# A change to a kernel

A Trainium2 kernel in raw Bass. Each change is traced through the code before it is run; then its result is given, and at the end why.

## The inputs

From the reference program:

~~~python
D_MODEL = 1024
BATCH = 1
SEQ = 256
DEPTH = 2
GRID_W = 64
CTX_LEN = 256
NORM_EPS = 1e-6
ROPE_BASE = 10000.0
Q_BLOCK = 128
MLA_HEADS = 6
MLA_Q_RANK = 256
MLA_KV_RANK = 128
MLA_NOPE = 64
MLA_ROPE = 32
MLA_V = 64
MLA_WIDTH = MLA_HEADS * MLA_V
MLA_SCALE = (MLA_NOPE + MLA_ROPE) ** -0.5
SWA_HEADS = 6
SWA_KV_HEADS = 2
SWA_REP = SWA_HEADS // SWA_KV_HEADS
SWA_HEAD_DIM = 64
SWA_WINDOW = 128
SWA_WIDTH = SWA_HEADS * SWA_HEAD_DIM
SWA_SCALE = SWA_HEAD_DIM ** -0.5
CONV_CH = 256
CONV_K = 3
MIX_WIDTH = MLA_WIDTH + SWA_WIDTH + CONV_CH
IN_SPLITS = (MLA_Q_RANK, MLA_KV_RANK, MLA_ROPE, SWA_WIDTH, SWA_KV_HEADS * SWA_HEAD_DIM, SWA_KV_HEADS * SWA_HEAD_DIM, CONV_CH, CONV_CH, CONV_CH)
IN_WIDTH = sum(IN_SPLITS)
N_EXPERTS = 16
EXPERT_FF = 512
EC_CAPACITY_FACTOR = 2
N_MOD = 6
HEAD_DIM = 64
N_HEADS = 4
MIX_WIDTH_2 = N_HEADS * HEAD_DIM
N_BRANCH = 4
MASK_VALUE = -1e30
SB_QBLOCK = 128
RWKV_DECAY_LORA = 64
RWKV_AAA_LORA = 64
RWKV_MV_LORA = 32
RWKV_GATE_LORA = 128
def setup_inputs(seed=0):
    out = dict(first_inputs(seed))
    for name, value in second_inputs(seed + 1).items():
        if name != "x":
            out[name + "_2"] = value
    return out
def setup_inputs(seed=0):
    import zlib
    import numpy as np
    out = dict(_drawn_inputs(seed))
    spreads = {}
    factors = {'norm1_g': 2.764,
     'mla_q_norm_g': 8.0,
     'mla_kv_norm_g': 8.0,
     'swa_sink': 64.0,
     'norm2_g': 3.036,
     'rwkv_k_k_2': 6.447,
     'rwkv_gn_w_2': 6.118,
     'rwkv_gn_b_2': 6.445,
     'rwkv_v0_2': 5.288,
     'hgrn_gn_g_2': 6.519,
     'norm2_g_2': 2.851,
     'final_g_2': 8.002}
    for name, (base, spread) in spreads.items():
        noise = np.random.default_rng([zlib.crc32(name.encode()), seed]).standard_normal(out[name].shape)
        drawn = base * np.exp(spread * noise) if base else spread * noise
        out[name] = jnp.asarray(drawn.astype(out[name].dtype))
    for name, factor in factors.items():
        out[name] = (out[name] * factor).astype(out[name].dtype)
    return out
~~~

## The kernel

This version passes the check below. Parts that the changes do not touch are left out, as marked.

~~~python
import numpy as np
import concourse.bass as bass
from concourse import mybir
from contextlib import ExitStack
F32 = mybir.dt.float32
U32 = mybir.dt.uint32
ALU = mybir.AluOpType
ACT = mybir.ActivationFunctionType
AX = mybir.AxisListType.X
P = 128
D = 1024
KD = D // P
S = 256
# ... lines 14 to 16 left out
L = 2
H1 = 6
NE, CAP, FF = 16, 32, 512
# ... lines 20 to 26 left out
def constants():
    cols, at, width = ([], []), {}, [0, 0]
    def put(name, a, first=False):
        a = np.asarray(a, np.float32)
        full = np.zeros((P, a.shape[1]), np.float32)
        full[:a.shape[0]] = a
        cols[first].append(full)
        at[name] = (first, width[first], a.shape[1])
        width[first] += a.shape[1]
# ... lines 36 to 49 left out
    put("seg", np.tile((i > 0)[None, :], (P, 4)))
# ... lines 51 to 70 left out
    put("cos_swa", np.tile(c, (4, 1)), True)
    put("sin_swa", np.tile(s, (4, 1)), True)
# ... lines 73 to 87 left out
    zero = np.concatenate([s, s, np.zeros((48, S))])
    put("cos_moba", np.concatenate([one, one]))
    put("sin_moba", np.concatenate([zero, zero]))
    put("rot_moba", rot(P, (0, 64), 8))
    e = np.zeros((32, 8, P), np.float32)
    for sg in range(8):
# ... lines 94 to 99 stand in the diff
CONST, CONST_AT, (N_BOTH, N_FIRST) = constants()
VECS = [
# ... lines 102 to 107 left out
class Book:
    def __init__(self):
# ... lines 110 to 127 stand in the diff
        return s, 1
# ... lines 129 to 135 stand in the diff
        kind, n = self.book.old.get(("join", self.engine, tag)) or ("chain", 0)
        return (self.sem(kind), n) if n else None
def program(nc, A, out, book, dbg=None, stop=None, RING=3):
    ctx = ExitStack()
    with ctx:
        def sb(name, n):
            return ctx.enter_context(nc.sbuf_tensor(name, [P, n], F32))
        def sem(name):
            return ctx.enter_context(nc.semaphore(name))
        tensor, scalar, vector = (Signals(n, nc, ctx, book) for n in ("tensor", "scalar", "vector"))
        loaded = [sem(f"slot_loaded_{i}") for i in range(RING)]
        const_loaded, small_loaded, stored = (sem(n) for n in ("const_loaded", "small_loaded", "stored"))
        V, SC, PE = nc.vector, nc.scalar, nc.tensor
# ... lines 149 to 153 left out
        mods = sb("mods", 2 * 96)[:, :].rearrange("p (l m s) -> p l m s", l=L, s=2)
        stat = sb("stat", 160)
# ... lines 156 to 161 left out
        AR1 = 16384
        n_first = N_FIRST + L * (2 * 576 + 768 + KD * NE + 12)
        AR = max(AR1 + n_first, 25096)
        arena = sb("arena", AR)
        o = AR1
        cst1 = arena[:, o:o + N_FIRST]
        o += N_FIRST
        uq = arena[:, o:o + L * 1152].rearrange("p (l k n) -> p l k n", l=L, k=2)
        o += L * 1152
        ukv = arena[:, o:o + L * 768].rearrange("p (l n) -> p l n", l=L)
        o += L * 768
# ... lines 173 to 178 stand in the diff
            return (cst1 if first else cst)[:, a:a + n]
        ident, ones = C("ident"), C("ones")
# ... lines 181 to 191 left out
        def mm(o, lhsT, rhs, k, n):
            return PE.matmul(o, lhsT, rhs, start=(k == 0), stop=(k == n - 1))
# ... lines 194 to 197 left out
        def take(pe, *key):
            if key[0] == "hgrn_scores":
                b = 6 + key[-1]
            else:
                b = turn[0] % rotating[0]
                turn[0] += 1
            if holder[b]:
                pe.wait_ge(*got(*holder[b]))
            holder[b] = key
            book.new[("bank",) + key] = b
            return banks[b]
        def bank(*key):
            return banks[book.old.get(("bank",) + key, 0)]
        def join(me, eng, tag):
            me.close(tag)
            for s in (tensor, scalar, vector):
                value = s.closed(tag)
                if value:
                    eng.wait_ge(*value)
        stream, used = [], {}
# ... lines 218 to 221 left out
        ADA_LATE = 12
# ... lines 223 to 256 left out
        def slot(n):
            src, k, w = stream[n]
            return ring[:, n % RING * SLOT:n % RING * SLOT + k * w].rearrange("p (k n) -> p k n", k=k)
        at = [0]
        def next_weights(pe):
            n = at[0]
            at[0] += 1
            pe.wait_ge(loaded[n % RING], 16 * (n // RING + 1))
            return slot(n)
        def chunk_read():
            book.new[("used", at[0] - 1)] = tensor.last
# ... lines 268 to 274 stand in the diff
                b = take(pe, "turned", s)
                PE.transpose(b[:, 0:n], stage[0:n, s, :], ident[0:n, 0:n]).then_inc(*tensor.mark("turned", s))
            b = take(pe, "sinks")
            mm(b[:, 0:12], ones[0:1, :], sink_row[:, 0:12], 0, 1).then_inc(*tensor.mark("sinks"))
            for s in range(2):
                for k in range(KD):
                    b = take(pe, "streams", s, k)
                    for j in range(2):
# ... lines 283 to 288 stand in the diff
                V.tensor_copy(dst, bank("turned", s)[:, 0:n]).then_inc(*vector.mark("turned", s))
            V.memset(sinkb, NEG).then_inc(*vector.mark("chain"))
            dve.wait_ge(*vector.now("chain"))
            dve.wait_ge(*tensor.at("sinks"))
            V.tensor_copy(sinkb[:, :, 6:12], bank("sinks")[:, 0:12].rearrange("p (l n) -> p l n", l=L))\
             .then_inc(*vector.mark("sinks"))
            for k in range(KD):
                dve.wait_ge(*tensor.at("streams", 0, k))
# ... lines 297 to 314 stand in the diff
                            vec[:, l * 48 + 4 * i:l * 48 + 4 * i + 4].unsqueeze(2).broadcast_to((P, 4, 2)), ALU.add)\
             .then_inc(*vector.mark("mods", l, i))
# ... lines 317 to 351 left out
        def project_tensor(pe, w, c0, n, T, key, parts=None):
# ... lines 353 to 356 left out
            last.then_inc(*tensor.mark(*key))
        def out_vector(dve, dst, src, *key):
            dve.wait_ge(*tensor.at(*key))
            V.tensor_copy(dst, src).then_inc(*vector.mark(*key))
        def out_scalar(act, dst, src, *key, func=ACT.Copy, **kw):
            act.wait_ge(*tensor.at(*key))
            SC.activation(dst, src, func, **kw).then_inc(*scalar.mark(*key))
        def rotate_tensor(pe, q, rot, K, key):
            b = take(pe, *key)
            mm(b[K, 0:S], rot, q, 0, 1).then_inc(*tensor.mark(*key))
# ... lines 367 to 372 left out
        def attend_tensor(pe, heads, prob, probT, tag, between=None):
            def scores(i):
                q, keys, nk = heads[i][0:3]
                for j in range(2):
                    b = take(pe, "scores", tag, i, j)
                    mm(b[:, 0:nk], q(j), keys, 0, 1).then_inc(*tensor.mark("scores", tag, i, j))
            def values(i):
                nk, vals, parts = heads[i][2:5]
                n = nk // P
                for j in range(2):
                    pe.wait_ge(*vector.at("probs", tag, i, j))
                    b = take(pe, "turned_probs", tag, i, j)
                    for k in range(n):
                        last = PE.transpose(b[:, k * P:(k + 1) * P], prob[i % 2][:, j, k * P:(k + 1) * P], ident)
                    last.then_inc(*tensor.mark("turned_probs", tag, i, j))
                b = take(pe, "attended", tag, i)
                for j in range(2):
                    pe.wait_ge(*got("turned_probs", tag, i, j))
                for k in range(n):
                    last = mm(b[parts, 0:S], vals(k), probT[i % 2][:, k, :], k, n)
                last.then_inc(*tensor.mark("attended", tag, i))
            for i in range(len(heads) + 1):
                if i < len(heads):
                    scores(i)
                if between:
                    between(i)
                if i:
                    values(i - 1)
        def attend_vector(dve, heads, prob, probT, tag, between=None):
            def stats(i):
                nk, mask, sink, scale = heads[i][2], heads[i][6], heads[i][7], heads[i][8]
                mx, nm, es = (stat[:, 32 + 8 * (i % 2) + 2 * n:34 + 8 * (i % 2) + 2 * n] for n in range(3))
# ... lines 405 to 437 left out
        def attend_scalar(act, heads, prob, probT, tag, between=None):
            def exps(i):
                nk, scale = heads[i][2], heads[i][8]
                nm, es, sm = (stat[:, 32 + 8 * (i % 2) + 2 * n:34 + 8 * (i % 2) + 2 * n] for n in (1, 2, 3))
                act.wait_ge(*vector.at("maxima", tag, i))
                if i >= 2:
                    act.wait_ge(*tensor.at("turned_probs", tag, i - 2, 1))
                for j in range(2):
                    SC.activation(prob[i % 2][:, j, 0:nk], bank("scores", tag, i, j)[:, 0:nk], ACT.Exp,
                                  bias=nm[:, j:j + 1], scale=scale, accum_out=sm[:, j:j + 1])\
                      .then_inc(*scalar.mark("scores", tag, i, j))
                SC.activation(es, es, ACT.Exp).then_inc(*scalar.mark("sink", tag, i))
            def outs(i):
                nk, parts, dst = heads[i][2], heads[i][4], heads[i][5]
                n = nk // P
                out_scalar(act, probT[i % 2][:, 0:n, 0:P],
                           bank("turned_probs", tag, i, 0)[:, 0:n * P].rearrange("p (k q) -> p k q", k=n),
                           "turned_probs", tag, i, 0)
                out_scalar(act, dst, bank("attended", tag, i)[parts, 0:S], "attended", tag, i)
            for i in range(len(heads) + 1):
                if i < len(heads):
                    exps(i)
                if between:
                    between(i)
                if i:
                    outs(i - 1)
        bcu, k96, cv = tiles(0, 6, 512), tiles(0, 6, 512), tiles(3072, 2, 512)
        swaq, kd, q96, vall = tiles(4096, 3, 512), tiles(5632, 2, 512), tiles(6656, 6, 512), tiles(9728, 4, 512)
        prob1 = [tiles(11776, 2, 512), tiles(12800, 2, 512)]
        probT1 = [tiles(13824, 4, 256), tiles(14848, 4, 256)]
# ... lines 468 to 481 left out
        def head_list(l, s):
            k0, nk = (0, T2) if s == 0 else (S, S)
            window = C("window").rearrange("p (a t) -> p a t", a=2)
            heads = []
            for hd in range(12):
                o = 64 * (hd % 2)
                parts = slice(o, o + 64)
                if hd < 6:
                    q = lambda j, hd=hd: q96[0:96, hd, s * S + j * P:s * S + j * P + P]
                    keys = k96[0:96, hd, k0:k0 + nk]
                    vals = lambda k, hd=hd: vall[:, k + 2 * s, 64 * hd:64 * hd + 64]
                else:
                    q = lambda j, hd=hd, parts=parts: swaq[parts, hd // 2 - 3, s * S + j * P:s * S + j * P + P]
                    keys = kd[parts, (hd - 6) // 3, k0:k0 + nk]
                    vals = lambda k, hd=hd: vall[:, k + 2 * s, 384 + 64 * ((hd - 6) // 3):448 + 64 * ((hd - 6) // 3)]
                heads.append((q, keys, nk, vals, parts, mix[parts, hd // 2, s * S:(s + 1) * S],
                              window if hd >= 6 and s == 0 else None, sinkb[:, l, hd:hd + 1],
                              MLA_SCALE if hd < 6 else HEAD_SCALE))
            return heads
        ROT_MLA = (C("rot_mla")[0:96, 0:96], C("cos_mla")[0:96, :], C("sin_mla")[0:96, :])
        def hybrid_tensor(pe, l):
# ... lines 503 to 514 left out
            last.then_inc(*tensor.mark("values", l))
            for g in range(2):
                b = take(pe, "keys", l, g)
                mm(b[:, :], C(f"dup{g}"), swak[:, 0, :], 0, 1).then_inc(*tensor.mark("keys", l, g))
                b = take(pe, "keys_rot", l, g)
                mm(b[:, 0:S], C(f"duprot{g}"), swak[:, 0, 0:S], 0, 1).then_inc(*tensor.mark("keys_rot", l, g))
# ... lines 521 to 529 left out
            pe.wait_ge(*vector.at("latent", l, "q"))
            for i in range(H1):
# ... lines 532 to 534 left out
                last.then_inc(*tensor.mark("q96", l, i))
            pe.wait_ge(*vector.at("latent", l, "kv"))
            for i in range(H1):
                b = take(pe, "k96", l, i)
                mm(b[LO, :], ukv[:, l, 128 * i:128 * i + 64], ckv[:, 0, :], 0, 1).then_inc(*tensor.mark("k96", l, i))
# ... lines 540 to 542 left out
                mm(b[:, 0:384], ckv[:, 0, j * P:(j + 1) * P], wv, 0, 1).then_inc(*tensor.mark("v_mla", l, j))
            for i in range(H1):
# ... lines 545 to 552 stand in the diff
                join(tensor, pe, ("ctx_done", l))
            for i in range(2):
                w = next_weights(pe)
# ... lines 556 to 562 left out
        def hybrid_vector(dve, l):
            TQ = T2 if l < L - 1 else S
            NS = TQ // S
# ... lines 566 to 591 left out
            for g in range(2):
                a, r = bank("keys", l, g), bank("keys_rot", l, g)
                dve.wait_ge(*tensor.at("keys", l, g))
                link(dve, V.tensor_tensor(kd[:, g, 0:S], a[:, 0:S], C("cos_swa"), ALU.mult))
                V.tensor_copy(kd[:, g, S:T2], a[:, S:T2]).then_inc(*vector.mark("keys", l, g))
# ... lines 597 to 602 left out
            for name, src, n, T, gname in (("q", cq, 2, TQ, "mla_q_norm_g"), ("kv", ckv, 1, T2, "mla_kv_norm_g")):
# ... lines 604 to 607 left out
                for i in range(n):
                    V.scalar_tensor_tensor(src[:, i, 0:T], src[:, i, 0:T], vc(gname, n * l + i), rstd[:, 0:T],
                                           ALU.mult, ALU.mult).then_inc(*vector.mark("latent", l, name))
                dve.wait_ge(*vector.now("latent"))
            for i in range(0, H1, 2):
                out_vector(dve, q96[0:96, i, 0:TQ], bank("q96", l, i)[0:96, 0:TQ], "q96", l, i)
            for i in range(0, H1, 2):
                out_vector(dve, k96[LO, i, :], bank("k96", l, i)[LO, :], "k96", l, i)
            for j in range(0, 4, 2):
                out_vector(dve, vall[:, j, 0:384], bank("v_mla", l, j)[:, 0:384], "v_mla", l, j)
            for i in range(H1):
                dve.wait_ge(*got("q96", l, i))
# ... lines 620 to 626 stand in the diff
                join(vector, dve, ("ctx_done", l))
            for d in range(KD):
                dve.wait_ge(*tensor.at("out", l, d))
                for s in range(NS):
                    xs = x[:, d, s * S:(s + 1) * S]
                    V.scalar_tensor_tensor(xs, bank("out", l, d)[:, s * S:(s + 1) * S], mods[:, l, 16 + d, s:s + 1], xs,
                                           ALU.mult, ALU.add).then_inc(*vector.mark("out", l, d))
            join(vector, dve, ("mixed", l))
        def hybrid_scalar(act, l):
# ... lines 636 to 650 left out
            for i in range(1, H1, 2):
                out_scalar(act, k96[LO, i, :], bank("k96", l, i)[LO, :], "k96", l, i)
            for j in range(1, 4, 2):
                out_scalar(act, vall[:, j, 0:384], bank("v_mla", l, j)[:, 0:384], "v_mla", l, j)
            act.wait_ge(*vector.at("rot", l, "kr"))
# ... lines 656 to 662 stand in the diff
                attend_scalar(act, head_list(l, 1), prob1, probT1, ("ctx", l))
                join(scalar, act, ("ctx_done", l))
            join(scalar, act, ("mixed", l))
        xg = arena[:, 0:8192].rearrange("p (k e c) -> p k e c", k=KD, e=NE)
        htok = arena[:, 8192:12288].rearrange("p (j d) -> p j d", j=4)
        sel = arena[:, 12288:14336].rearrange("p (s j e c) -> p s j e c", s=2, j=2, e=NE)
        aff = arena[:, 14336:14400].rearrange("p (j s e) -> p j s e", j=2, s=2)
        posT = arena[:, 14400:14464].rearrange("p (j s e) -> p j s e", j=2, s=2)
        affT, work, pos = (arena[0:32, 14464 + 256 * i:14720 + 256 * i] for i in range(3))
# ... lines 672 to 681 stand in the diff
            T, CS = NS * S, NS * CAP
            norm_tensor(pe, T, ("n2", l))
# ... lines 684 to 691 left out
            for j in range(2 * NS):
                for half in range(2):
# ... lines 694 to 696 left out
                    last.then_inc(*tensor.mark("htok", l, j, half))
            pe.wait_ge(*vector.at("aff", l))
# ... lines 699 to 701 left out
            last.then_inc(*tensor.mark("affT", l))
            pe.wait_ge(*vector.at("pos", l))
# ... lines 704 to 706 left out
            last.then_inc(*tensor.mark("posT", l))
            pe.wait_ge(*scalar.at("htok", l, 2 * NS - 1, 1))
            for s in range(NS):
                pe.wait_ge(*vector.at("sel", l, s, 1))
                for k in range(KD):
# ... lines 712 to 714 left out
                    last.then_inc(*tensor.mark("xg", l, s, k))
            for s in range(NS):
                for g in range(4):
                    sp = C("spread")[0:32, (4 * s + g) * P:(4 * s + g + 1) * P]
                    b = take(pe, "slot_of", l, s, g)
                    mm(b[:, 0:S], sp, pos, 0, 1).then_inc(*tensor.mark("slot_of", l, s, g))
                    b = take(pe, "weight_of", l, s, g)
                    mm(b[:, 0:S], sp, affT, 0, 1).then_inc(*tensor.mark("weight_of", l, s, g))
            join(tensor, pe, ("gathered", l))
            n0 = expert_chunk[l]
            assert at[0] == n0
# ... lines 726 to 749 stand in the diff
            for b in range(8):
                holder[b] = None
            for s in range(NS):
                for d in range(KD):
                    b = take(pe, "scattered", l, s, d)
                    for g in range(4):
                        last = mm(b[:, 0:S], yst[:, s, g, d * P:(d + 1) * P], scat[:, s, g, :], g, 4)
                    last.then_inc(*tensor.mark("scattered", l, s, d))
            join(tensor, pe, ("moe", l))
        def moe_vector(dve, l):
            NS = 2 if l < L - 1 else 1
            CS = NS * CAP
# ... lines 762 to 774 left out
            for s in range(NS):
# ... lines 776 to 779 left out
                V.tensor_tensor(a, a, mx[:, :, s:s + 1].broadcast_to((P, 2, NE)), ALU.mult).then_inc(*vector.mark("aff", l))
            dve.wait_ge(*tensor.at("affT", l))
            V.tensor_copy(affT, bank("affT", l)[0:32, 0:S]).then_inc(*vector.mark("chain"))
            V.tensor_copy(work, bank("affT", l)[0:32, 0:S]).then_inc(*vector.mark("affT", l))
            dve.wait_ge(*vector.now("affT"))
# ... lines 785 to 789 left out
            V.tensor_tensor(pos, pos, work, ALU.mult).then_inc(*vector.mark("pos", l))
            out_vector(dve, posT.rearrange("p j s e -> p (j s e)"), bank("posT", l)[:, 0:64], "posT", l)
            dve.wait_ge(*vector.now("posT"))
            for s in range(NS):
                for j in range(2):
                    V.tensor_tensor(sel[:, s, j], posT[:, j, s, :].unsqueeze(2).broadcast_to((P, NE, CAP)),
                                    C("slots").unsqueeze(1).broadcast_to((P, NE, CAP)), ALU.is_equal)\
                     .then_inc(*vector.mark("sel", l, s, j))
# ... lines 798 to 801 left out
            dve.wait_ge(*tensor.at("xg", l, NS - 1, KD - 1))
# ... lines 803 to 811 left out
            join(vector, dve, ("gathered", l))
# ... lines 813 to 827 stand in the diff
                    dve.wait_ge(*tensor.at("scattered", l, s, d))
                    xs = x[:, d, s * S:(s + 1) * S]
                    V.scalar_tensor_tensor(xs, bank("scattered", l, s, d)[:, 0:S], mods[:, l, 40 + d, s:s + 1], xs,
                                           ALU.mult, ALU.add).then_inc(*vector.mark("scattered", l, s, d))
            join(vector, dve, ("moe", l))
        def moe_scalar(act, l):
            NS = 2 if l < L - 1 else 1
            CS = NS * CAP
            norm_scalar(act, NS * S, ("n2", l))
            for s in range(NS):
                a = aff[:, :, s, :]
                act.wait_ge(vector.sem("router"), book.old.get(("vector", "shifted", l, s), 1))
# ... lines 840 to 843 left out
            for s in range(NS):
                for k in range(1, KD, 2):
                    out_scalar(act, xg[:, k, :, s * CAP:(s + 1) * CAP],
                               bank("xg", l, s, k)[:, :].rearrange("p (e c) -> p e c", e=NE), "xg", l, s, k)
            join(scalar, act, ("gathered", l))
            with act.Fori(0, NE // 4) as g:
# ... lines 850 to 864 stand in the diff
            a = arena[:, o:o + n]
            o += n
# ... lines 867 to 870 left out
        ys = [chan() for _ in range(4)]
# ... lines 872 to 882 left out
        NT, AkT, RbT, RkT, Tm, TT, Xm = (place(1024) for _ in range(7))
# ... lines 884 to 890 left out
        def turn_tensor(pe, src, *key):
# ... lines 892 to 895 left out
            last.then_inc(*tensor.mark(*key))
        def halves(b):
            return b[:, :].rearrange("p (j c) -> p j c", j=2)
        def head_sum_tensor(pe, src, *key):
            b = take(pe, *key)
            mm(b[:, :], C("heads"), src, 0, 1).then_inc(*tensor.mark(*key))
# ... lines 902 to 953 left out
        def moba_heads():
            causal = C("causal").rearrange("p (a t) -> p a t", a=2)
            heads = []
# ... lines 957 to 1043 left out
        def hgrn_vector(dve, l):
# ... lines 1045 to 1071 left out
            for lev in range(LEVELS + 1):
                n = 2 ** (lev + 1)
                half = n // 2
# ... lines 1075 to 1130 left out
        def rwkv_tensor(pe, l):
            W = rwkv_buffers()
# ... lines 1133 to 1140 left out
                last.then_inc(*tensor.mark("lora", l, dst))
# ... lines 1142 to 1145 left out
                last.then_inc(*tensor.mark("vmix1", l))
# ... lines 1147 to 1150 left out
                last.then_inc(*tensor.mark("vmix2", l))
# ... lines 1152 to 1196 left out
                    last.then_inc(*tensor.mark("dT", l, lev, par))
# ... lines 1198 to 1201 left out
                    last.then_inc(*tensor.mark("dTT", l, lev, par))
# ... lines 1203 to 1216 left out
                last.then_inc(*tensor.mark("W", l, j))
# ... lines 1218 to 1222 left out
                last.then_inc(*tensor.mark("SA", l, j))
# ... lines 1224 to 1247 left out
        def rwkv_vector(dve, l):
            W = rwkv_buffers()
            ld, av, gv, kk, Bc, rt, at_, bt, kt = (W[n] for n in ("ld", "av", "gv", "kk", "B", "rt", "at", "bt", "kt"))
# ... lines 1251 to 1293 left out
            V.tensor_tensor(ld, rt, ld, ALU.subtract).then_inc(*vector.mark("exponents", l))
            yield
            dve.wait_ge(*tensor.at("bonus", l))
            V.tensor_tensor(av, halves(bank("bonus", l)), v_, ALU.mult).then_inc(*vector.mark("bonus", l))
# ... lines 1298 to 1301 left out
            V.tensor_tensor(kt, kt, k_, ALU.mult).then_inc(*vector.mark("decayed", l))
# ... lines 1303 to 1306 left out
                V.tensor_scalar(kx[:, c, :], kt[:, c, 0:P], endx[:, c:c + 1], None, ALU.mult).then_inc(*vector.mark("moved", l))
# ... lines 1308 to 1332 left out
                    dve.wait_ge(*tensor.at("dTT", l, lev, par))
                    V.tensor_tensor(Tm[:, hs], Tm[:, hs], bank("dT", l, lev, par)[:, :], ALU.add).then_inc(*vector.mark("dT", l, lev, par))
                    V.tensor_tensor(TT[:, hs], TT[:, hs], bank("dTT", l, lev, par)[:, :], ALU.add).then_inc(*vector.mark("dTT", l, lev, par))
# ... lines 1336 to 1356 left out
        def rwkv_scalar(act, l):
            W = rwkv_buffers()
# ... lines 1359 to 1363 left out
                act.wait_ge(*tensor.at("lora", l, dst))
# ... lines 1365 to 1372 left out
                act.wait_ge(*tensor.at("vmix2", l))
# ... lines 1374 to 1410 left out
        Wm, SA = Xm[:, 0:512].rearrange("p (j c) -> p j c", j=2), Xm[:, 512:1024].rearrange("p (j c) -> p j c", j=2)
# ... lines 1412 to 1576 left out
        def ffn_scalar(act, l):
            norm_scalar(act, S, ("m2", l))
            for f in range(0, NF, 2):
                act.wait_ge(*tensor.at("ffn_gate", l, f))
                SC.activation(hid[:, f:f + 2, :], halves(bank("ffn_gate", l, f)), ACT.Silu).then_inc(*scalar.mark("ffn_gate", l, f))
# ... lines 1582 to 1614 left out
        late_loaded = sem("late_loaded")
        if dbg: dstored = sem("dstored")
# ... lines 1617 to 1623 left out
        def debug(me, eng, name):
            if dbg is not None and name in dbg:
                join(me, eng, ("debug", name))
                eng.wait_ge(dstored, 16 * (1 + list(dbg).index(name)))
        with nc.Block() as block:
            @block.tensor
            def _(pe):
                turn[0], at[0] = 0, 0
                pe.wait_ge(const_loaded, 16)
                pe.wait_ge(small_loaded, 16 * len(small_list))
# ... lines 1634 to 1639 stand in the diff
                for l in range(L):
                    hybrid_tensor(pe, l)
                    if l == 0: debug(tensor, pe, "xa")
                    moe_tensor(pe, l)
                    if l == 0: debug(tensor, pe, "x0")
# ... lines 1645 to 1653 left out
                for j in range(2):
                    for half in range(2):
                        pe.wait_ge(*vector.at("normed", "final2", 4 * half + 3))
# ... lines 1657 to 1659 left out
                        last.then_inc(*tensor.mark("tokens", j, half))
            @block.vector
            def _(dve):
# ... lines 1663 to 1684 left out
                    out_vector(dve, otok[:, j, 0:512], bank("tokens", j, 0)[:, :], "tokens", j, 0)
            @block.scalar
# ... lines 1687 to 1692 stand in the diff
                    if l == 0: debug(scalar, act, "xa")
                    moe_scalar(act, l)
                    if l == 0: debug(scalar, act, "x0")
# ... lines 1696 to 1703 left out
                for j in range(2):
                    out_scalar(act, otok[:, j, 512:1024], bank("tokens", j, 1)[:, :], "tokens", j, 1)
            @block.sync
            def _(sp):
# ... lines 1708 to 1714 stand in the diff
                if dbg:
                    for i, nm in enumerate(dbg):
                        for s in (tensor, scalar, vector):
                            val = s.closed(("debug", nm))
                            if val: pass
                n = RING
                ecs = {expert_chunk[l]: l for l in range(L)}
                while n < len(stream):
                    m = n - RING
                    if m in ecs:
                        l = ecs[m]
# ... lines 1726 to 1735 stand in the diff
                                    step(g, q, c)
                                    qq, cc = q + (c + RING) // 3, (c + RING) % 3
                                    src = sources[cc].rearrange("e (k p) n -> p e k n", p=P)[:, bass.ds(4 * g + qq, 1)]
                                    later = m + 3 * q + c + RING
                                    sp.dma_start(slot(later), src.rearrange("p e k n -> p (e k) n"))\
# ... lines 1741 to 1750 left out
                    n += 1
                sp.wait_ge(*vector.at("tokens", 1, 0))
# ... lines 1753 to 1768 stand in the diff
        "rwkv_g2_2", "rwkv_k_k_2", "rwkv_k_a_2", "rwkv_r_k_2", "rwkv_gn_w_2", "rwkv_gn_b_2", "rwkv_v0_2",
        "rwkv_v1_2", "rwkv_v2_2", "hgrn_lb_logits_2", "hgrn_gn_g_2", "w_branch_2", "w_out_2", "norm2_g_2",
        "w_ffn_gate_2", "w_ffn_up_2", "w_ffn_down_2", "final_g_2"]
def kernel(**inputs):
# ... lines 1773 to 1776 left out
    book = Book()
    for _ in range(2):
# ... lines 1779 to 1786 left out
~~~

## The check

Each version is built for the chip and then run in the instruction-level simulator with its race detector on. The run must end, and the outputs must be finite and agree with the reference within bounds. A version can fail by a data race, a semaphore race, a deadlock, NaN or inf, wrong values, a read of memory that it has not written, or a refusal by the build. The simulator fills memory that was never written with NaN and refuses most reads of bytes that still belong to an earlier tile. The race detector takes semaphore waits and drains, with what follows from them, as order. Queue order serves between TensorE's matmuls and transposes, except in the row-tile case below; on another engine it does not order a compute instruction's write after an earlier compute instruction's read, whatever the distance. It also counts as data races, when nothing orders them, two engines on one PSUM bank and 32-partition quadrant, reads included; two matmuls from different row tiles of one tiling mode into one bank and quadrant; and two Pool instructions in which different Q7 cores both read or both write the same 16 partitions, the cores being counted from each operand's start partition. A wait on an engine's compute instruction covers its earlier compute instructions. Most reads of SBUF or PSUM bytes last written under another tensor's name are refused, padding included.

## Change 1, to the kernel above

~~~diff
--- before.py
+++ after.py
@@ -94,6 +94,7 @@
         for p in range(P):
             e[(sg // 4) * 16 + (sg % 4) * 4 + p // CAP, sg, p] = 1.0
     put("spread", e.reshape(32, -1), True)
+    put("pick", (i[:, None] % 32 == np.arange(2)[None, :]))
     put("slot", (i % CAP + 1)[:, None], True)
     put("slots", np.tile(np.arange(1, CAP + 1)[None, :], (P, 1)), True)
     return np.concatenate(cols[0] + cols[1], 1), at, width
@@ -110,18 +111,27 @@
         self.old, self.new = {}, {}
     def turn(self):
         self.old, self.new = self.new, {}
+FAMILY = {w: family for family, words in {
+    "routing": ("aff", "affT", "pos", "posT", "sel", "xg", "htok"), "scatter": ("slot", "weight", "scattered"),
+    "heads": ("q96", "k96", "v", "keys", "values", "latent"), "lora": ("vmix1", "vmix2"),
+    "solve": ("NT", "dT", "dTT", "level"), "state": ("W", "SA"),
+    "decays": ("bonus", "rk", "moved", "decayed", "exponents", "exponentials"), "turned": ("streams", "sinks", "cond"),
+}.items() for w in words}
+def family(kind):
+    word = kind.split("_")[0]
+    return FAMILY.get(word, word)
 class Signals:
     def __init__(self, engine, nc, ctx, book):
         self.engine, self.nc, self.ctx, self.book, self.sems, self.n = engine, nc, ctx, book, {}, {}
         self.last = None
     def sem(self, kind):
-        kind = kind.split("_")[0]
+        kind = family(kind)
         if kind not in self.sems:
             self.sems[kind] = self.ctx.enter_context(self.nc.semaphore(f"{self.engine}_{kind}"))
             self.n[kind] = 0
         return self.sems[kind]
     def mark(self, *key):
-        s, kind = self.sem(key[0]), key[0].split("_")[0]
+        s, kind = self.sem(key[0]), family(key[0])
         self.n[kind] += 1
         self.book.new[(self.engine,) + key] = self.n[kind]
         self.last = (kind, self.n[kind])
@@ -129,7 +139,7 @@
     def at(self, *key):
         return self.sem(key[0]), self.book.old.get((self.engine,) + key, 1)
     def now(self, kind):
-        return self.sem(kind), self.n[kind.split("_")[0]]
+        return self.sem(kind), self.n[family(kind)]
     def close(self, tag):
         self.book.new[("join", self.engine, tag)] = self.last
     def closed(self, tag):
@@ -173,6 +183,10 @@
         rtr = arena[:, o:o + L * 128].rearrange("p (l k e) -> p l k e", l=L, k=KD)
         o += L * 128
         sinkb = arena[:, o:o + L * 12].rearrange("p (l n) -> p l n", l=L)
+        o += L * 12
+        cond32 = arena[:, o:o + 32 * KD].rearrange("p (k n) -> p k n", k=KD)
+        cond_rows = arena[:, AR1 - 512:AR1]
+        assert o + 32 * KD <= AR
         banks = [ctx.enter_context(nc.psum_tensor(f"bank{i}", [P, 512], F32)) for i in range(8)]
         def C(name):
             first, a, n = CONST_AT[name]
@@ -268,7 +282,6 @@
         stage = arena[:, 0:384].rearrange("p (s c) -> p s c", c=P)
         xtok = arena[:, 512:512 + 4096].rearrange("p (s j d) -> p s j d", s=2, j=2)
         sink_row = stat[0:1, 128:152]
-        cond = stat[:, 80:96].rearrange("p (s k) -> p s k", s=2)
         TURNS = ((0, P), (1, rows - P), (2, 16))
         def start_tensor(pe):
             for s, n in TURNS:
@@ -283,6 +296,7 @@
                         last = PE.transpose(b[:, j * P:(j + 1) * P], xtok[:, s, j, k * P:(k + 1) * P], ident)
                     last.then_inc(*tensor.mark("streams", s, k))
         def start_vector(dve):
+            V.memset(cond32, 0.0).then_inc(*vector.mark("turned_cond"))
             for s, n in TURNS:
                 dve.wait_ge(*tensor.at("turned", s))
                 dst = vec[:, s * P:s * P + n] if s < 2 else stat[:, 64:80]
@@ -297,18 +311,29 @@
                 V.tensor_copy(x[:, k, 0:S], bank("streams", 0, k)[:, 0:S]).then_inc(*vector.mark("streams", 0, k))
         def start_scalar(act):
             act.wait_ge(*vector.at("turned", 2))
-            SC.activation(stat[:, 80:96], stat[:, 64:80], ACT.Silu).then_inc(*scalar.mark("cond"))
+            act.wait_ge(*vector.at("turned_cond"))
+            SC.activation(cond32[:, :, 0:2], stat[:, 64:80].rearrange("p (s k) -> p k s", s=2), ACT.Silu).then_inc(*scalar.mark("cond"))
             for k in range(KD):
                 act.wait_ge(*tensor.at("streams", 1, k))
                 SC.activation(x[:, k, S:T2], bank("streams", 1, k)[:, 0:S], ACT.Copy).then_inc(*scalar.mark("streams", 1, k))
+        def rows_tensor(pe, l, i):
+            w = next_weights(pe)
+            b = take(pe, "mods_rows", l, i)
+            for k in range(KD):
+                g = k % 4
+                last = mm(b[32 * g:32 * g + 32, :], cond32[:, k, :], w[:, k, :], k // 4, KD // 4)
+            last.then_inc(*tensor.mark("mods_rows", l, i))
+            chunk_read()
+        def rows_scalar(act, l, i):
+            if (l, i) != (0, 0):
+                act.wait_ge(*tensor.at("mods", *((l, i - 1) if i else (l - 1, 11))))
+            out_scalar(act, cond_rows, bank("mods_rows", l, i)[:, :], "mods_rows", l, i)
         def ada_tensor(pe, l, i):
-            w = next_weights(pe)
+            pe.wait_ge(*scalar.at("mods_rows", l, i))
             b = take(pe, "mods", l, i)
             for m in range(4):
-                for k in range(KD):
-                    last = mm(b[:, 2 * m:2 * m + 2], w[:, k, m * P:(m + 1) * P], cond[:, :, k], k, KD)
+                last = mm(b[:, 2 * m:2 * m + 2], cond_rows[:, m * P:(m + 1) * P], C("pick"), 0, 1)
             last.then_inc(*tensor.mark("mods", l, i))
-            chunk_read()
         def ada_vector(dve, l, i):
             dve.wait_ge(*tensor.at("mods", l, i))
             V.tensor_tensor(mods[:, l, 4 * i:4 * i + 4, :], bank("mods", l, i)[:, 0:8].rearrange("p (m s) -> p m s", s=2),
@@ -545,8 +570,12 @@
                 pe.wait_ge(*got("q96", l, i))
                 rotate_tensor(pe, q96[0:96, i, 0:S], ROT_MLA[0], slice(0, 96), ("rot", l, "q", i))
             join(tensor, pe, ("heads", l))
-            attend_tensor(pe, head_list(l, 0), prob1, probT1, ("lat", l),
-                          lambda i: ada_tensor(pe, 1, i) if l == 0 and i < ADA_LATE else None)
+            def ada(i):
+                if l == 0 and i:
+                    ada_tensor(pe, 1, i - 1)
+                if l == 0 and i < ADA_LATE:
+                    rows_tensor(pe, 1, i)
+            attend_tensor(pe, head_list(l, 0), prob1, probT1, ("lat", l), ada)
             join(tensor, pe, ("lat_done", l))
             if l < L - 1:
                 attend_tensor(pe, head_list(l, 1), prob1, probT1, ("ctx", l))
@@ -620,7 +649,7 @@
                 rotate_vector(dve, q96[0:96, i, 0:S], ROT_MLA[1], ROT_MLA[2], slice(0, 96), ("rot", l, "q", i))
             join(vector, dve, ("heads", l))
             attend_vector(dve, head_list(l, 0), prob1, probT1, ("lat", l),
-                          lambda i: ada_vector(dve, 1, i) if l == 0 and i < ADA_LATE else None)
+                          lambda i: ada_vector(dve, 1, i - 1) if l == 0 and i else None)
             join(vector, dve, ("lat_done", l))
             if l < L - 1:
                 attend_vector(dve, head_list(l, 1), prob1, probT1, ("ctx", l))
@@ -656,7 +685,8 @@
             for i in range(H1):
                 SC.activation(k96[HI, i, :], krb[HI, 0, :], ACT.Copy).then_inc(*scalar.mark("chain"))
             join(scalar, act, ("heads", l))
-            attend_scalar(act, head_list(l, 0), prob1, probT1, ("lat", l))
+            attend_scalar(act, head_list(l, 0), prob1, probT1, ("lat", l),
+                          lambda i: rows_scalar(act, 1, i) if l == 0 and i < ADA_LATE else None)
             SC.activation(mix[:, 6:8, 0:TQ], cv[:, :, 0:TQ], ACT.Copy).then_inc(*scalar.mark("chain"))
             join(scalar, act, ("lat_done", l))
             if l < L - 1:
@@ -672,10 +702,11 @@
         m8 = arena[0:32, 15232:15240]
         scat = h[:, 0:4, :].rearrange("p a b -> p (a b)").rearrange("p (s g t) -> p s g t", s=2, g=4)
         yst = arena[:, 8192:16384].rearrange("p (s g d) -> p s g d", s=2, g=4)
-        hid1 = h[:, 4:5, :].rearrange("p a b -> p (a b)").rearrange("p (i f c) -> p i f c", i=2, f=4)
-        GB, UB, YB = (0, 4), (1, 5), ((2, 3), (6, 7))
-        gate_made, up_made, half_made = sem("gate_made"), sem("up_made"), sem("half_made")
-        silu_done, hid_done = sem("silu_done"), sem("hid_done")
+        hid1, hidT = h[:, 4, :].rearrange("p (i f) -> p i f", i=2), h[:, 5, :].rearrange("p (i b n) -> p i b n", i=2, b=2)
+        xe = h[:, 6:8, :].rearrange("p i (k c) -> p i k c", k=KD)
+        GB, UB, YB, TB = (0, 4), (1, 5), (2, 6), (3, 7)
+        xe_ready, gate_made, up_made, down_made = sem("xe_ready"), sem("gate_made"), sem("up_made"), sem("down_made")
+        silu_done, hid_done, turned_made, turned_out = sem("silu_done"), sem("hid_done"), sem("turned_made"), sem("turned_out")
         half_out = sem("half_out_scalar"), sem("half_out_vector")
         def moe_tensor(pe, l):
             NS = 2 if l < L - 1 else 1
@@ -726,24 +757,30 @@
             with pe.Fori(0, NE // 4) as g:
                 for q in range(4):
                     e = NE * l + q
+                    pe.wait_ge(xe_ready, e + 1 + 4 * g)
+                    pe.wait_ge(hid_done, max(e - 1, 0) + 4 * g)
                     for c, (B, made) in enumerate(((GB, gate_made), (UB, up_made))):
                         n = n0 + 3 * q + c
                         pe.wait_ge(loaded[n % RING], 16 * (n // RING + 1) + (16 * 12 // RING) * g)
-                        if c == 0:
-                            pe.wait_ge(hid_done, max(e - 1, 0) + 4 * g)
-                        for f in range(4):
-                            for k in range(KD):
-                                last = mm(banks[B[q % 2]][:, 64 * f:64 * f + CS], slot(n)[:, k, f * P:(f + 1) * P],
-                                          xg[:, k, bass.ds(4 * g + q, 1), 0:CS].rearrange("p e c -> p (e c)"), k, KD)
+                        for k in range(KD):
+                            for hf_ in range(2):
+                                last = mm(banks[B[q % 2]][64 * hf_:64 * hf_ + 64, 0:256], xe[:, q % 2, k, :],
+                                          slot(n)[:, k, hf_ * 256:(hf_ + 1) * 256], k, KD)
                         last.then_inc(made, 1)
+                    pe.wait_ge(hid_done, e + 1 + 4 * g)
+                    for b in range(2):
+                        last = PE.transpose(banks[TB[q % 2]][:, b * P:(b + 1) * P], hid1[:, q % 2, b * P:(b + 1) * P], ident)
+                    last.then_inc(turned_made, 1)
                     n = n0 + 3 * q + 2
                     pe.wait_ge(loaded[n % RING], 16 * (n // RING + 1) + (16 * 12 // RING) * g)
-                    pe.wait_ge(hid_done, e + 1 + 4 * g)
+                    pe.wait_ge(turned_out, e + 1 + 4 * g)
                     for half in range(2):
                         pe.wait_ge(half_out[half], max(e - 1, 0) + 4 * g)
-                        for f in range(4):
-                            last = mm(banks[YB[q % 2][half]][0:CS, :], hid1[:, q % 2, f, 0:CS], slot(n)[:, f, half * 512:(half + 1) * 512], f, 4)
-                        last.then_inc(half_made, 1)
+                    for f in range(4):
+                        for half in range(2):
+                            last = mm(banks[YB[q % 2]][64 * half:64 * half + 64, :], hidT[:, q % 2, f % 2, 64 * (f // 2):64 * (f // 2) + 64],
+                                      slot(n)[:, f, half * 512:(half + 1) * 512], f, 4)
+                    last.then_inc(down_made, 1)
             at[0] += 3 * NE
             for i in range(2):
                 pe.wait_ge(half_out[i], NE * (l + 1))
@@ -813,15 +850,16 @@
             with dve.Fori(0, NE // 4) as g:
                 for q in range(4):
                     e = NE * l + q
-                    hd = hid1[:, q % 2, :, 0:CS]
-                    uv = banks[UB[q % 2]][:, 0:256].rearrange("p (f c) -> p f c", f=4)[:, :, 0:CS]
                     dve.wait_ge(silu_done, e + 1 + 4 * g)
                     dve.wait_ge(up_made, e + 1 + 4 * g)
-                    V.tensor_tensor(hd, hd, uv, ALU.mult).then_inc(hid_done, 1)
-                    dve.wait_ge(half_made, 2 * e + 2 + 8 * g)
+                    V.tensor_tensor(hid1[:, q % 2], hid1[:, q % 2], banks[UB[q % 2]][:, 0:256], ALU.mult).then_inc(hid_done, 1)
+                    dve.wait_ge(turned_made, e + 1 + 4 * g)
+                    dve.wait_ge(down_made, max(e - 1, 0) + 4 * g)
+                    V.tensor_copy(hidT[:, q % 2].rearrange("p b n -> p (b n)"), banks[TB[q % 2]][:, 0:256]).then_inc(turned_out, 1)
+                    dve.wait_ge(down_made, e + 1 + 4 * g)
                     for s in range(NS):
                         ins = V.tensor_copy(yst[32 * q:32 * q + 32, s, bass.ds(g, 1), 512:1024].rearrange("p g d -> p (g d)"),
-                                            banks[YB[q % 2][1]][s * CAP:(s + 1) * CAP, :])
+                                            banks[YB[q % 2]][64 + s * CAP:64 + (s + 1) * CAP, :])
                     ins.then_inc(half_out[1], 1)
             for s in range(NS):
                 for d in range(KD):
@@ -850,15 +888,28 @@
                 for q in range(4):
                     e = NE * l + q
                     act.wait_ge(gate_made, e + 1 + 4 * g)
-                    act.wait_ge(half_made, max(2 * e - 2, 0) + 8 * g)
-                    gv = banks[GB[q % 2]][:, 0:256].rearrange("p (f c) -> p f c", f=4)[:, :, 0:CS]
-                    SC.activation(hid1[:, q % 2, :, 0:CS], gv, ACT.Silu).then_inc(silu_done, 1)
-                    act.wait_ge(half_made, 2 * e + 1 + 8 * g)
+                    act.wait_ge(turned_made, max(e - 1, 0) + 4 * g)
+                    SC.activation(hid1[:, q % 2], banks[GB[q % 2]][:, 0:256], ACT.Silu).then_inc(silu_done, 1)
+                    act.wait_ge(down_made, e + 1 + 4 * g)
                     for s in range(NS):
                         ins = SC.activation(yst[32 * q:32 * q + 32, s, bass.ds(g, 1), 0:512].rearrange("p g d -> p (g d)"),
-                                            banks[YB[q % 2][0]][s * CAP:(s + 1) * CAP, :], ACT.Copy)
+                                            banks[YB[q % 2]][s * CAP:(s + 1) * CAP, :], ACT.Copy)
                     ins.then_inc(half_out[0], 1)
             join(scalar, act, ("moe", l))
+        def moe_pool(pool, l):
+            n = (2 if l < L - 1 else 1) * CAP
+            for s in (tensor, scalar, vector):
+                value = s.closed(("gathered", l))
+                if value:
+                    pool.wait_ge(*value)
+            if n < 2 * CAP:
+                nc.gpsimd.memset(xe[:, :, :, n:2 * CAP], 0.0)
+            with pool.Fori(0, NE // 4) as g:
+                for q in range(4):
+                    e = NE * l + q
+                    pool.wait_ge(up_made, max(e - 1, 0) + 4 * g)
+                    nc.gpsimd.tensor_copy(xe[:, q % 2, :, 0:n], xg[:, :, bass.ds(4 * g + q, 1), 0:n].rearrange("p k e c -> p k (e c)"))\
+                      .then_inc(xe_ready, 1)
         o = 0
         def place(n):
             nonlocal o
@@ -1634,6 +1685,7 @@
                 start_tensor(pe)
                 pe.wait_ge(*scalar.at("cond"))
                 for i in range(12):
+                    rows_tensor(pe, 0, i)
                     ada_tensor(pe, 0, i)
                 pe.wait_ge(late_loaded, 16 * (1 + len(late_list)))
                 join(tensor, pe, "start")
@@ -1687,6 +1739,8 @@
             def _(act):
                 loads_scalar(act)
                 start_scalar(act)
+                for i in range(12):
+                    rows_scalar(act, 0, i)
                 join(scalar, act, "start")
                 for l in range(L):
                     hybrid_scalar(act, l)
@@ -1708,7 +1762,7 @@
                 def load(n):
                     sp.dma_start(slot(n), stream[n][0]).then_inc(loaded[n % RING], 16)
                 def wait_used(n):
-                    kind, v = book.old.get(("used", n)) or ("mods", 1)
+                    kind, v = book.old.get(("used", n)) or ("mods_rows", 1)
                     sp.wait_ge(tensor.sem(kind), v)
                 for n in range(RING):
                     load(n)
@@ -1726,10 +1780,7 @@
                         sources = [A[w][l] for w in ("exp_w_gate", "exp_w_up", "exp_w_down")]
                         def step(g, q, c):
                             e = NE * l + q
-                            if c == 2:
-                                sp.wait_ge(half_made, 2 * e + 2 + 8 * g)
-                            else:
-                                sp.wait_ge((gate_made, up_made)[c], e + 1 + 4 * g)
+                            sp.wait_ge((gate_made, up_made, down_made)[c], e + 1 + 4 * g)
                         with sp.Fori(0, NE // 4 - 1) as g:
                             for q in range(4):
                                 for c in range(3):
@@ -1753,16 +1804,21 @@
                 sp.wait_ge(*scalar.at("tokens", 1, 1))
                 sp.dma_start(out[0].rearrange("(j p) d -> p j d", p=P), otok).then_inc(stored, 16)
                 sp.wait_ge(stored, 16)
+            def dstore(pool, nm):
+                views = {"xa": x, "x0": x, "y_sb": ys[0], "y_moba": ys[2], "y_hgrn": ys[3], "y_rwkv": ys[1]}
+                for s in (tensor, scalar, vector):
+                    val = s.closed(("debug", nm))
+                    if val: pool.wait_ge(*val)
+                pool.dma_start(dbg[nm], views[nm]).then_inc(dstored, 16)
+                pool.wait_ge(dstored, 16 * (1 + list(dbg).index(nm)))
             @block.gpsimd
             def _(pool):
+                for l in range(L):
+                    moe_pool(pool, l)
+                    if dbg and l == 0 and "x0" in dbg: dstore(pool, "x0")
                 if dbg:
-                    views = {"xa": x, "x0": x, "y_sb": ys[0], "y_moba": ys[2], "y_hgrn": ys[3], "y_rwkv": ys[1]}
                     for nm in dbg:
-                        for s in (tensor, scalar, vector):
-                            val = s.closed(("debug", nm))
-                            if val: pool.wait_ge(*val)
-                        pool.dma_start(dbg[nm], views[nm]).then_inc(dstored, 16)
-                        pool.wait_ge(dstored, 16 * (1 + list(dbg).index(nm)))
+                        if nm != "x0": dstore(pool, nm)
 _INS = ["x", "c", "ctx", "c_ctx", "ada_w", "ada_b", "norm1_g", "w_in", "mla_q_norm_g", "mla_w_uq", "mla_kv_norm_g",
         "mla_w_ukv", "swa_sink", "conv_w", "w_o", "norm2_g", "router_w", "exp_w_gate", "exp_w_up", "exp_w_down",
         "final_norm_g", "norm1_g_2", "w_in_2", "rwkv_mu_2", "rwkv_w0_2", "rwkv_w2_2", "rwkv_a0_2", "rwkv_a2_2",
~~~

### Trace

1. The hunks, in order:
   - Constants: `pick`, [128, 2], joins `cst`.
   - `FAMILY` merges semaphore kinds.
   - `cond32` (256 columns after `sinkb`) and `cond_rows` (arena 15872 to 16384) appear, with an assert.
   - `cond` in `stat` goes; `memset(cond32)` and a new Silu output view come in.
   - `rows_tensor`, `rows_scalar` and a new `ada_tensor` split the modulation product into two.
   - The `between` callbacks in the layer 0 latent attention shift by one on PE and DVE, and ACT gets one.
   - MoE: new views `hid1`, `hidT`, `xe` in `h[:, 4:8]`; banks `GB, UB, YB, TB`; new semaphores; token-stationary gate/up, transposes, and a down product in two column halves.
   - `moe_pool` is new. Start loops, `wait_used`, `step` and the debug store are adjusted.

2. Semaphore families. Could a family name map elsewhere when `close` stores it and `closed` calls `self.sem(kind)` again? The stored kind is `routing`, `scatter`, `heads`, `lora`, `solve`, `state`, `decays` or `turned`; none is a key of `FAMILY`, so `family` returns it unchanged. `wait_used` follows the same path. Counts are per engine object, `mark` numbers them in program order, and each semaphore is still raised by one engine. `now` reads `self.n[family(kind)]` after `self.sem` created it. Merging therefore keeps each value meaning the same instruction.

3. The constant. `i[:, None] % 32 == np.arange(2)[None, :]` gives rows p with p%32 equal to 0 or 1. `i` also serves in `(i % CAP + 1)[:, None]` for per-partition slots, so it indexes partitions. `pick` goes without `True` into `cst`, as do names used outside the first part. PE waits `const_loaded, 16` before start. The load statement is left out.

4. The condition values. DVE writes all 256 columns of `cond32` with 0, marked `turned_cond`; ACT waits for it and for `turned, 2`, then writes `cond32[:, :, 0:2]` from `stat[:, 64:80]` viewed `p k s`. Output and input are both [128, 8, 2]. PE waits `scalar.at("cond")`. All 32 stationary columns are defined.

5. `rows_tensor`. k=0: g=0, partitions 0 to 31, start. k=3: partitions 96 to 127, start. k=4: g=0 again, `k // 4` = 1, no start, stop. Does the start of g=1 clear g=0's bits? The Trainium skill's PSUM page limits the zero region to the bank and the quadrants written, so no. The tiles are column tiles with all 128 rows, allowed in one bank. All 128 partitions by 512 columns are written before ACT copies them.

6. `ada_tensor`. Out[f, s] is the sum over p of `cond_rows[p, 128m + f] * pick[p, s]`, that is rows s, 32+s, 64+s, 96+s: the four partial sums over k of pair (g, g+4). All eight k are covered. Four start matmuls into disjoint columns clear bits but not data. Values agree with the former product.

7. `cond_rows` reuse and start order. PE: rows 0, wait `scalar mods_rows 0`, mods 0, rows 1. ACT: copy 0, then wait `tensor mods (0,0)`, copy 1; last, (0,11) waits (0,10). For (1,0) it waits `("mods", 0, 11)`. Every overwrite follows the read. `xtok` ends at 4608, so start data is clear of 15872.

8. Attention, layer 0. PE at i=0: scores 0, rows(1,0). At i=5: scores 5, mods(1,4), rows(1,5), values 4. At i=12: mods(1,11), values 11. ACT at i=5: exps 5, then rows_scalar 5 waits mods(1,4), then outs 4. Is there a cycle? mods(1,4) needs ACT copy 4, which precedes ACT's outs 3; rows 5 precedes values 4 on PE. None of these needs outs 4. DVE runs `ada_vector(1, i-1)`; its loop is left out, though PE and ACT both call `between` through i=12.
   Bank turns: seven takes per trip. With eight rotating banks, `turned_probs(i-1,0)` takes the bank of rows(i-1), already copied by ACT; rows(i) takes that of mods(i-2), read by DVE a trip earlier. With six banks, `attended(i-1)` would take scores(i,0), read by exps(i), also earlier in ACT order. No cycle either way.
   Memory: `probT1` ends at 14848+1024 = 15872, exactly where `cond_rows` starts. Other temporaries are left out; the `heads` join separates earlier ones.

9. Arena room. `cond32` ends at 16384 + N_FIRST + 4120 + 256; the assert needs N_FIRST at most 4336. N_FIRST cannot be formed from the printed lines, so this remains a small open risk.

10. Expert inputs. `xg` is 8192 = 8*16*64 columns; Pool copies [128, 8, n] to `xe[:, q%2]`, SBUF to SBUF. It first waits for all three `gathered` joins, so `h[:, 6:8]` has no readers left. Reuse: expert 2 waits `up_made >= 1`, after expert 0's gate and up; expert 4 (q=0, g=1) waits 4, stricter than 3 yet met since expert 3's input is already given; expert 16 waits 15, expert 31 waits 30. In layer 1 n=32: `memset` fills columns 32 to 63, the copies write 0 to 31, and `xe_ready` covers the memset. Both use the same cores for the same partitions.

11. Gate and up. Stationary [128, 64], output partitions 64h to 64h+63, columns 0:256. Interleaved groups start on separate quadrants. Bank reuse waits `hid_done >= e-1`, which implies silu of e-2. ACT waits `turned_made >= e-1` before overwriting `hid1[q%2]`; DVE multiplies after silu and up. At g=1, q=0 the waits become 4: PE had already waited for hid 3 and issued transposes 3.

12. Transposes and down. `hid1` row 64h+c, column 128b+r, is feature 256h+128b+r; after transposing it sits at `hidT[r, b, 64h+c]`. Block f=2h+b is read as `f % 2`, `64 * (f // 2)`: right. `hidT` overwrite waits `down_made >= e-1`. The TB bank is reused only after PE waited `turned_out`. YB is written after both `half_out >= e-1`. Do ACT and DVE meet in YB? ACT reads partitions 0 to 63, DVE 64 to 127: different quadrants, which the skill's PSUM page permits. Start partitions 0, 32, 64, 96 with 32 rows are sound. In layer 1 padding rows are zero throughout.

13. Waits per expert: xe, gate, silu, up, hid, transpose, `turned_out`, down, two outs. DVE's `turned_out` precedes its wait on `down_made >= e+1`, so nothing circles. SP frees the slots by `gate_made`, `up_made`, `down_made`, each after the slot's last matmul. After the loop, PE waits both `half_out >= NE*(l+1)`; having consumed every `xe_ready`, its `moe` join also orders Pool's reads of `xg`.

14. Weighing. The riskiest new access is ACT's write of `cond_rows` during attention, closed against PE by the `("mods", l, i-1)` wait and against `probT1` by the 15872 boundary. Left-out temporaries and N_FIRST keep some doubt. No fault is found in the printed lines; a pass is expected.

Verdict before the run: it passes the check (chance of passing: 84 in 100).

### Result

The version passed the check.

## Why change 1 passed

A near version failed with a data race:

~~~text
RaceCondition: Single-core race (core 0)
READ(arena) without proper synchronization with prior op WRITE(arena) that updates late_loaded to 16, but this READ only waited on late_loaded >= 0. The prior op is SDMA packets on HWDGE queue of Activation (qActDynamicHW) engines 0,1,2,3,4,5,6,7,8,9,10,11,12,13,14,15 (#27 on engine 0).
Prior Instruction I-9845 : ACT DMACopy out=[dt.float32@arena_set+16384:[[25096, 128], [1, 3331]]] in=[dt.float32@consts_set+4353:[[7684, 128], [1, 3331]]] queue=qActDynamicHW mode=Copy oob_is_err=True cce_op=AluOpType.bypass single_packet=False ant_dge_precooked=True  update:S[late_loaded]+=16
[cut]
~~~

From that version to this one (the hunks that bear on the fault; 2 others are left out):

~~~diff
--- before.py
+++ after.py
@@ -95,5 +95,5 @@
             e[(sg // 4) * 16 + (sg % 4) * 4 + p // CAP, sg, p] = 1.0
     put("spread", e.reshape(32, -1), True)
-    put("pick", (i[:, None] % 32 == np.arange(2)[None, :]), True)
+    put("pick", (i[:, None] % 32 == np.arange(2)[None, :]))
     put("slot", (i % CAP + 1)[:, None], True)
     put("slots", np.tile(np.arange(1, CAP + 1)[None, :], (P, 1)), True)
~~~

The easiest place to break is the read of `C("pick")` in `ada_tensor`. Layer 0's twelve calls run in the PE start loop, before `pe.wait_ge(late_loaded, 16 * (1 + len(late_list)))`. Only `pe.wait_ge(const_loaded, 16)` and the small-load wait stand before `start_tensor`, so `pick` must lie in the constants that `const_loaded` covers.

`put("pick", ...)` without `True` puts it in `cst`. The near version passed `True`, which put it in `cst1` at `arena[:, o:o + N_FIRST]` from `AR1` = 16384. Its message names that load: an Activation-queue DMA into arena+16384, 3331 columns, raising `late_loaded` to 16, against a read that had waited only for `late_loaded >= 0`. The message does not name the reader. It is likely the `pick` matmul: `cond_rows` ends at 16384, and `cond32` started at 16384 + 3331 + 4120 = 23835, past the written range, which ends at 19715.

The deciding rule, from the check and the message, is that a read of bytes that a DMA on the Activation queue wrote needs a wait covering that DMA. The Trainium skill's DMA page agrees: data has landed only once the full semaphore increment has arrived. The load statement for `cst` is left out; the pass supports that `const_loaded` covers it.

The `moe_pool` and `dstore` edits do not explain this message.

On a chip. No chip run of this version is shown, and a pass in the simulator leaves that open.

The trace in hindsight. The forecast was right. Step 3 came nearest: `pick` goes "into `cst`" and PE waits `const_loaded, 16`. It did not set this against the later `late_loaded` wait, and step 14 ranked `cond_rows` as riskiest instead, so the decisive placement was noted but not weighed.
Step 2 is false as a full list: "The stored kind is `routing`, `scatter`, `heads`, `lora`, `solve`, `state`, `decays` or `turned`". Unlisted words such as `mods` and `out` are also stored, and map to themselves, so its conclusion stands.
Step 9's doubt is closed: the message gives 3331 for the near version, so 3329 here; the end is 16384 + 3329 + 4120 + 256 = 24089, within 25096.
Steps 3 and 8 rested partly on left-out lines (the `cst` load, DVE's loop); the pass supports both.

To carry over. When a change adds a constant read in a start phase, check which load fills the part it is placed in and whether that load's wait precedes the first read on the reading engine.
